# A change to a kernel

A Trainium2 kernel in Tile for eight cores. Each change is traced through the code before it is run; then its result is given, and at the end why.

## The inputs

From the reference program:

~~~python
D_MODEL = 1024
BATCH = 1
SEQ = 1024
DEPTH = 1
CTX_LEN = 256
GRID_W = 64
ATTN_HEADS = 4
ATTN_HEAD_DIM = 64
ATTN_V_DIM = 2 * ATTN_HEAD_DIM
ATTN_QK_W = ATTN_HEADS * 2 * ATTN_HEAD_DIM
ATTN_V_W = ATTN_HEADS * ATTN_V_DIM
CONV_W = 512
CONV_K = 3
MIX_W = ATTN_V_W + CONV_W
PROJ_W = 2 * ATTN_QK_W + ATTN_V_W + 3 * CONV_W
Q_BLOCK = 128
ROPE_BASE = 10000.0
ROT_AXIS = ATTN_HEAD_DIM // 2
N_EXPERTS = 16
CAP_FACTOR = 2
D_EXPERT = 1024
EPS = 1e-6
kernel_name = "hybrid_diffattn_shortconv_ecmoe_dit"
_drawn_inputs = setup_float32
def setup_float32(seed: int = 0) -> dict:
    key = jax.random.key(0)
    ks = jax.random.split(key, 24)
    f32 = jnp.float32
    nrm = lambda k, shape, s: jax.random.normal(k, shape, f32) * s
    gain = lambda k: 1.0 + 0.05 * jax.random.normal(k, (DEPTH, D_MODEL), f32)
    return {
        "x": nrm(ks[0], (BATCH, SEQ, D_MODEL), 1.0),
        "c": nrm(ks[1], (BATCH, D_MODEL), 1.0),
        "ctx": nrm(ks[2], (BATCH, CTX_LEN, D_MODEL), 1.0),
        "c_ctx": nrm(ks[3], (D_MODEL,), 1.0),
        "w_ada": nrm(ks[4], (DEPTH, D_MODEL, 6 * D_MODEL), 0.5 * D_MODEL ** -0.5),
        "b_ada": nrm(ks[5], (DEPTH, 6 * D_MODEL), 0.01),
        "norm_pre_mix": gain(ks[6]),
        "norm_post_mix": gain(ks[7]),
        "norm_pre_ffn": gain(ks[8]),
        "norm_post_ffn": gain(ks[9]),
        "w_in": nrm(ks[10], (DEPTH, D_MODEL, PROJ_W), D_MODEL ** -0.5),
        "conv_w": nrm(ks[11], (DEPTH, CONV_K, CONV_W), CONV_K ** -0.5),
        "lambda_q1": nrm(ks[12], (DEPTH, ATTN_HEAD_DIM), 0.1),
        "lambda_k1": nrm(ks[13], (DEPTH, ATTN_HEAD_DIM), 0.1),
        "lambda_q2": nrm(ks[14], (DEPTH, ATTN_HEAD_DIM), 0.1),
        "lambda_k2": nrm(ks[15], (DEPTH, ATTN_HEAD_DIM), 0.1),
        "subln_g": 1.0 + 0.05 * jax.random.normal(ks[16], (DEPTH, ATTN_V_DIM), f32),
        "w_out": nrm(ks[17], (DEPTH, MIX_W, D_MODEL), MIX_W ** -0.5),
        "w_router": nrm(ks[18], (DEPTH, D_MODEL, N_EXPERTS), D_MODEL ** -0.5),
        "w_gate": nrm(ks[19], (DEPTH, N_EXPERTS, D_MODEL, D_EXPERT), D_MODEL ** -0.5),
        "w_up": nrm(ks[20], (DEPTH, N_EXPERTS, D_MODEL, D_EXPERT), D_MODEL ** -0.5),
        "w_down": nrm(ks[21], (DEPTH, N_EXPERTS, D_EXPERT, D_MODEL), D_EXPERT ** -0.5),
    }
def setup_float32(seed=0):
    import zlib
    import numpy as np
    out = dict(_drawn_inputs(seed))
    spreads = {}
    factors = {'norm_post_ffn': 3.813,
     'lambda_q1': 2.726,
     'lambda_q2': 8.0,
     'lambda_k2': 3.059,
     'subln_g': 3.413}
    for name, (base, spread) in spreads.items():
        noise = np.random.default_rng([zlib.crc32(name.encode()), seed]).standard_normal(out[name].shape)
        drawn = base * np.exp(spread * noise) if base else spread * noise
        out[name] = __import__('jax').numpy.asarray(drawn.astype(out[name].dtype))
    for name, factor in factors.items():
        out[name] = (out[name] * factor).astype(out[name].dtype)
    return out
def setup_inputs():
    return {k: jnp.asarray(v).astype(jnp.bfloat16) for k, v in setup_float32(0).items()}
~~~

## The kernel

This version passes the check below. Parts that the changes do not touch are left out, as marked.

~~~python
import math
import numpy as np
from concourse import mybir, bass
dt = mybir.dt
AX = mybir.AxisListType.X
ALU = mybir.AluOpType
AF = mybir.ActivationFunctionType
BF, FH, F32 = dt.bfloat16, dt.float16, dt.float32
M8 = ("core_a", "core_b", "hbm")
M4 = ("core_a", "core_b")
EPS = 1e-6
def input_shard_spec():
    return {
# ... lines 14 to 17 left out
        "b_ada": (None, M8),
        "conv_w": (None, None, M4),
    }
def _consts():
    p = np.arange(128)
    ident = np.eye(128)
    R = np.zeros((128, 128))
    for m in range(128):
        b = m % 64
        blk = b // 16
        src, sg = (m + 16, -1.0) if blk in (0, 2) else (m - 16, 1.0)
        R[src, m] = sg
    tri = (p[:, None] < p[None, :]).astype(np.float64)
    ones = np.ones((128, 128))
    iota = np.tile(np.arange(128) - 1000.0, (128, 1))
    mask = np.zeros((128, 4))
# ... lines 34 to 40 stand in the diff
    inv = 10000.0 ** (-np.arange(0, 32, 2) / 32.0)
    ar = row[:, None] * inv[None]
    ac = col[:, None] * inv[None]
    ang = np.concatenate([ar, ar, ac, ac], -1)
    cs = np.stack([np.cos(ang), np.sin(ang)], 0).transpose(0, 2, 1)
    cs = np.concatenate([cs, cs], 1).transpose(1, 0, 2)
    E = np.zeros((48, 16, 128))
# ... lines 48 to 50 left out
    return (c16, np.ascontiguousarray(cs).astype(np.float16), E.reshape(48, 2048).astype(np.float16),
            ident.astype(np.float32))
def kernel(tc, ins, outs):
    nc = tc.nc
    out = outs[0]
    G = [list(range(8))]
    V, S, P, T, D = nc.vector, nc.scalar, nc.gpsimd, nc.tensor, nc.sync
    c16_np, cs_np, e48_np, idf_np = _consts()
    c16_d = nc.inline_tensor(c16_np, name="cst16")
# ... lines 60 to 65 stand in the diff
    with tc.sbuf_pool(name="sb", bufs=1) as sb, tc.sbuf_pool(name="wk", bufs=2) as wk, \
            tc.psum_pool(name="pa", bufs=2) as pa, tc.psum_pool(name="pb", bufs=2) as pb, \
            tc.psum_pool(name="pc", bufs=2) as pc:
        def A(name):
            return pa.tile([128, 1024], F32, name=name, tag="a")
        def B(name):
            return pb.tile([128, 512], F32, name=name, tag="b")
        def C(name):
# ... lines 74 to 188 stand in the diff
                T.transpose(ptb[:, k, :], xn[:, i, k * 128:(k + 1) * 128], identb[:])
            dst = xT[:, :, 1 + i * 128:1 + (i + 1) * 128] if i < 8 else xcT[:, :, (i - 8) * 128:(i - 7) * 128]
            if i % 2 == 0:
# ... lines 192 to 349 stand in the diff
                        T.matmul(ps[:, 0:n1 - n0], lhsT=qf[r0:r0 + 64, qt * 128:(qt + 1) * 128], rhs=kT[r0:r0 + 64, n0:n1],
                                 start=True, stop=True)
                        V.reduce_max(mx3[:, m * 2 + ql, pi:pi + 1], ps[:, 0:n1 - n0], axis=AX)
            for m in range(2):
                V.reduce_max(mxp[:, m * 64 + 2 * qh:m * 64 + 2 * qh + 2], mx3[:, 2 * m:2 * m + 2, :], axis=AX)
            pmt = B("pmt")
            pmtb = pmt[:].bitcast(BF)[:, 0:128]
            T.transpose(pmtb, mxp[:], identb[:])
# ... lines 358 to 364 stand in the diff
                    kt = kp * 2 + k2
                    for m in range(2):
                        r0 = m * 64
                        T.matmul(st[:, m * 512 + k2 * 256:m * 512 + (k2 + 1) * 256], lhsT=kT[r0:r0 + 64, kt * 128:(kt + 1) * 128],
                                 rhs=qf[r0:r0 + 64, qh * 256:(qh + 1) * 256], start=True, stop=False)
                    for m in range(2):
                        r0 = m * 64
# ... lines 372 to 405 stand in the diff
            cc.wait_inc(cc.sems[0], inc, acquire=[rec[:]])
        gcol = sb.tile([128, 2, 8], F32, name="gcol")
        V.tensor_tensor(gcol[:, 0, :], mv[:, 16:24, 0], cols[:, 39:47], op=ALU.mult)
        V.tensor_tensor(gcol[:, 1, :], mv[:, 40:48, 0], cols[:, 47:55], op=ALU.mult)
        G12 = sb.tile([128, 2, 1024], FH, name="G12")
        for g in range(2):
            dg = sb.tile([128, 8, 128], FH, name="dg", tag=("ds1", "ds2")[g])
            for k in range(8):
                V.tensor_scalar(dg[:, k], ident, gcol[:, g, k:k + 1], None, op0=ALU.mult)
            pgx = A("pgx")
            for hf in range(2):
                T.matmul(pgx[:, hf * 512:(hf + 1) * 512], lhsT=ones, rhs=dg[:, hf * 4:(hf + 1) * 4].rearrange("p a b -> p (a b)"),
                         start=True, stop=True)
            S.copy(G12[:, g], pgx[:])
        s2 = sb.tile([128, 8], F32, name="s2v")
        V.scalar_tensor_tensor(s2[:], mv[:, 32:40, 0], 1.0, cols[:, 30:38], op0=ALU.add, op1=ALU.mult)
        sh2 = sb.tile([128, 8], F32, name="sh2v")
        V.tensor_copy(sh2[:], mv[:, 24:32, 0])
        wrs = sb.tile([128, 8, 16], F32, name="wrs")
        V.tensor_tensor(wrs[:], wr[:], s2[:].unsqueeze(2).broadcast_to([128, 8, 16]), op=ALU.mult)
        wrf = sb.tile([128, 8, 16], F32, name="wrf")
        V.tensor_copy(wrf[:], wr[:])
        sh2b = sb.tile([128, 8, 128], F32, name="sh2b", tag="t4y")
        V.tensor_copy(sh2b[:], sh2[:].unsqueeze(2).broadcast_to([128, 8, 128]))
        pbe = B("pbe")
        for k in range(8):
            T.matmul(pbe[:, 0:16], lhsT=sh2b[:, k], rhs=wrf[:, k], start=k == 0, stop=k == 7)
        be = sb.tile([128, 16], F32, name="be")
        V.tensor_copy(be[:], pbe[:, 0:16])
        pmx = A("pmx")
        for hf in range(2):
            for j in range(8):
                a_, hh = divmod(j, 4)
                T.matmul(pmx[:, hf * 512:(hf + 1) * 512], lhsT=rec[:, a_, 2 * hh:2 * hh + 2, :].rearrange("p r t -> p (r t)"),
                         rhs=wo[:, j, hf * 512:(hf + 1) * 512], start=j == 0, stop=j == 7)
        sm = sb.tile([128, 1], F32, name="sm")
        S.activation(junk[:], pmx[:], AF.Square, accum_out=sm[:])
        rm = sb.tile([128, 1], F32, name="rm")
        rms_rstd(rm[:], sm[:], 1024)
        ht = sb.tile([128, 1024], F32, name="ht", tag="t4y")
        hh_ = sb.tile([128, 1024], F32, name="hh", tag="t4h")
        V.scalar_tensor_tensor(ht[:], pmx[:], rm[:], G12[:, 0], op0=ALU.mult, op1=ALU.mult)
        V.tensor_tensor(hh_[:], ht[:], xown[:], op=ALU.add)
        hb = sb.tile([128, 1024], BF, name="hb", tag="kt")
        V.tensor_copy(hb[:], hh_[:])
        hall = sb.tile([128, 8, 1024], BF, name="hall", tag="s1")
        with tc.collective(replica_groups=G, shared_outs=[hall[:]], sems=1) as cc:
            inc = cc.remote_dma_broadcast_einops(hall[:], hb[:], remote_sem=cc.sems[0], repeat="R p f -> S p R f")
            cc.wait_inc(cc.sems[0], inc, acquire=[hall[:]])
        sh_ = sb.tile([128, 1], F32, name="ssh")
# ... lines 456 to 464 stand in the diff
        hT = sb.tile([128, 8, 128], F32, name="hT", tag="t4y")
        S.copy(hT[:].rearrange("p a b -> p (a b)"), pht[:])
        pl = B("pl")
        for k in range(8):
            T.matmul(pl[:, 0:16], lhsT=hT[:, k], rhs=wrs[:, k], start=k == 0, stop=k == 7)
        lg = sb.tile([128, 16], F32, name="lg")
        V.scalar_tensor_tensor(lg[:], pl[:, 0:16], pay2[:, 16:17], be[:], op0=ALU.mult, op1=ALU.add)
        nm = sb.tile([128, 1], F32, name="nm")
        V.tensor_reduce(nm[:], lg[:], axis=AX, op=ALU.max, negate=True)
        ex = sb.tile([128, 16], F32, name="ex")
        es = sb.tile([128, 1], F32, name="es")
        S.activation(ex[:], lg[:], AF.Exp, bias=nm[:], accum_out=es[:])
        V.reciprocal(es[:], es[:])
        V.tensor_scalar(pay2[:, 0:16], ex[:], es[:], None, op0=ALU.mult)
        b3 = sb.tile([128, 3, 16], BF, name="b3")
        r1 = sb.tile([128, 16], F32, name="r1")
        r2 = sb.tile([128, 16], F32, name="r2")
        V.tensor_copy(b3[:, 0], pay2[:, 0:16])
        V.tensor_tensor(r1[:], pay2[:, 0:16], b3[:, 0], op=ALU.subtract)
        V.tensor_copy(b3[:, 1], r1[:])
        V.tensor_tensor(r2[:], r1[:], b3[:, 1], op=ALU.subtract)
        V.tensor_copy(b3[:, 2], r2[:])
        pt3 = B("pt3")
        pt3b = pt3[:].bitcast(BF)[0:48, 0:128]
        T.transpose(pt3b, b3[:].rearrange("p a b -> p (a b)"), identb[:])
        V.tensor_copy(pay2[0:48, 20:84].bitcast(BF), pt3b)
        affr = sb.tile([128, 8, 84], F32, name="affr", tag="snd")
        with tc.collective(replica_groups=G, shared_outs=[affr[:]], sems=1) as cc:
            inc = cc.remote_dma_broadcast_einops(affr[:], pay2[:], remote_sem=cc.sems[0], repeat="R p f -> S p R f")
            cc.wait_inc(cc.sems[0], inc, acquire=[affr[:]])
        a2 = sb.tile([128, 2, 8], F32, name="a2")
        V.tensor_copy(a2[:], affr[:, :, bass.ds(pid * 2, 2)].rearrange("p r e -> p e r"))
# ... lines 497 to 500 left out
        affT = sb.tile([48, 8, 128], BF, name="affT")
        V.tensor_copy(affT[:], affr[0:48, :, 20:84].bitcast(BF))
        sel = sb.tile([128, 2, 8], FH, name="sel")
        NB = 4
        arow2 = sb.tile([128, 2, 1024], F32, name="arow2", tag="s6")
        for e in range(2):
            par_ = A("parow")
# ... lines 508 to 515 left out
            cmp_ = sb.tile([128, 8, NB * 128], BF, name="cmp", tag="cmp")
# ... lines 517 to 532 left out
        T.matmul(ppv, lhsT=tri, rhs=sel[:], start=True, stop=False)
        T.matmul(ppv, lhsT=ones, rhs=inc_[:, :, 0:8], start=False, stop=True)
# ... lines 535 to 546 left out
        for k in range(8):
# ... lines 548 to 551 left out
            V.tensor_scalar(xsT[:, k], pxs[:, 0:256], s2[:, k:k + 1], sh2[:, k:k + 1], op0=ALU.mult, op1=ALU.add)
        yo = sb.tile([128, 2, 2, 1024], BF, name="yo", tag="s6")
        yb, OT = yo[:, 0], yo[:, 1]
        for e in range(2):
            hTe = sb.tile([128, 8, 128], BF, name="hTe", tag=f"hte{e}")
            for fq in range(2):
                pgt = B("pgt")
                put = C("put")
# ... lines 560 to 567 left out
                sl_ = sb.tile([128, 512], F32, name="sl", tag=("sl0", "sl1")[fq])
                S.activation(sl_[:], pgt[:], AF.Silu)
                V.tensor_tensor(hTe[:, fq * 4:(fq + 1) * 4].rearrange("p a b -> p (a b)"), sl_[:], put[:], op=ALU.mult)
            py = A("py")
            for hf in range(2):
                for f in range(8):
                    T.matmul(py[:, hf * 512:(hf + 1) * 512], lhsT=hTe[:, f], rhs=wd[e][:, f, hf * 512:(hf + 1) * 512],
                             start=f == 0, stop=f == 7)
            S.copy(yb[:, e, 0:512], py[:, 0:512])
            V.tensor_copy(yb[:, e, 512:1024], py[:, 512:1024])
            po_ = B("poT")
            pob = po_[:].bitcast(BF)
            for i in range(8):
                T.transpose(pob[:, i * 128:(i + 1) * 128], OHg[:, e, i], identb[:])
            V.tensor_copy(OT[:, e], pob)
        snd2 = sb.tile([128, 8, 1024], BF, name="snd2", tag="s1")
        for i in range(8):
            pf = A("pf")
            for hf in range(2):
                for e in range(2):
                    T.matmul(pf[:, hf * 512:(hf + 1) * 512], lhsT=OT[:, e, i * 128:(i + 1) * 128],
                             rhs=yb[:, e, hf * 512:(hf + 1) * 512], start=e == 0, stop=e == 1)
            S.copy(snd2[:, i, 0:512], pf[:, 0:512])
            V.tensor_copy(snd2[:, i, 512:1024], pf[:, 512:1024])
        ff = sb.tile([128, 1024], BF, name="ff", tag="ds1")
# ... lines 593 to 598 stand in the diff
        rms_rstd(rf[:], sf[:], 1024)
        ht2 = sb.tile([128, 1024], F32, name="ht2", tag="t4y")
        V.scalar_tensor_tensor(ht2[:], ff[:], rf[:], G12[:, 1], op0=ALU.mult, op1=ALU.mult)
        ob = sb.tile([128, 1024], BF, name="ob", tag="ds2")
        V.tensor_tensor(ob[:], ht2[:], hh_[:], op=ALU.add)
        oall = sb.tile([128, 8, 1024], BF, name="oall", tag="s7")
        with tc.collective(replica_groups=G, shared_outs=[oall[:]], sems=1) as cc:
            inc = cc.remote_dma_broadcast_einops(oall[:], ob[:], remote_sem=cc.sems[0], repeat="R p f -> S p R f")
            cc.wait_inc(cc.sems[0], inc, acquire=[oall[:]])
        D.dma_start(out=out[0].rearrange("(r p) f -> p r f", p=128), in_=oall[:])
~~~

## The check

Each version is built for the chip and then run in the instruction-level simulator with its race detector on. The run must end, and the outputs must be finite and agree with the reference within bounds. A version can fail by a data race, a semaphore race, a deadlock, NaN or inf, wrong values, a read of memory that it has not written, or a refusal by the build. The simulator fills memory that was never written with NaN and refuses most reads of bytes that still belong to an earlier tile. Tile gives a tile its slot at its first write; tiles of one tag take their slots in the order in which the code first writes them, while other ready work may be reordered; a deadlock over slots is found when the kernel is built.

## Change 1, to the kernel above

~~~diff
--- before.py
+++ after.py
@@ -34,7 +34,7 @@
     for q in range(128):
         if q % 64 < 4:
             mask[q, q % 64] = 1.0
-    c16 = np.concatenate([ident, R, tri, ones, iota, mask, np.zeros((128, 4))], 1).astype(np.float16)
+    c16 = np.concatenate([ident, R, tri, ones, iota, mask, np.tile(np.array([0.0, 1.0, 1.0, 0.0]), (128, 1))], 1).astype(np.float16)
     rows = 16
     row = np.repeat(np.arange(rows), 64).astype(np.float64)
     col = np.tile(np.arange(64), rows).astype(np.float64)
@@ -60,6 +60,9 @@
     cs_d = nc.inline_tensor(cs_np, name="cstrope")
     e48_d = nc.inline_tensor(e48_np, name="cste48")
     idf_d = nc.inline_tensor(idf_np, name="cstidf")
+    def after(late, early):
+        tc.add_manual_dep(late.ins, early.ins.name, mybir.DependencyInfo(mybir.DependencyClass.Sync, mybir.DependencyReason.DATA),
+                          reason="issue order")
     pid = nc.partition_id()
     h = pid // 2
     par = pid % 2
@@ -74,115 +77,115 @@
             return pc.tile([128, 512], F32, name=name, tag="c")
         vec = sb.tile([64, 128], BF, name="vec")
         V.memset(vec[:], 0.0)
-        D.dma_start(out=vec[0:8, :], in_=ins["c"][0, :].rearrange("(k p) -> k p", p=128))
-        D.dma_start(out=vec[8:16, :], in_=ins["c_ctx"][:].rearrange("(k p) -> k p", p=128))
-        D.dma_start(out=vec[16:22, :], in_=ins["b_ada"][0, :].rearrange("(k p) -> k p", p=128))
-        D.dma_start(out=vec[22:30, :], in_=ins["norm_pre_mix"][0, :].rearrange("(k p) -> k p", p=128))
-        c16 = sb.tile([128, 648], FH, name="c16")
-        D.dma_start(out=c16[:], in_=c16_d[:, :])
         s2t = sb.tile([128, 8192], BF, name="s2t", tag="s2")
         wada = s2t[:, 0:6144].rearrange("p (k n) -> p k n", k=8)
         xcT = s2t[:, 6144:8192].rearrange("p (k n) -> p k n", k=8)
+        c16 = sb.tile([128, 648], FH, name="c16")
+        S.dma_start(out=vec[0:8, :], in_=ins["c"][0, :].rearrange("(k p) -> k p", p=128))
+        S.dma_start(out=vec[8:16, :], in_=ins["c_ctx"][:].rearrange("(k p) -> k p", p=128))
+        D.dma_start(out=c16[:, 0:128], in_=c16_d[:, 0:128])
         wsrc = ins["w_ada"][0].rearrange("(k p) n -> p k n", p=128)
-        D.dma_start(out=wada[:, 0:4], in_=wsrc[:, 0:4])
-        D.dma_start(out=wada[:, 4:8], in_=wsrc[:, 4:8])
+        for k in range(0, 8, 2):
+            D.dma_start(out=wada[:, k:k + 2], in_=wsrc[:, k:k + 2])
         xown = sb.tile([128, 1024], BF, name="xown")
         D.dma_start(out=xown[:], in_=ins["x"][0, bass.ds(pid * 128, 128), :])
+        S.dma_start(out=vec[16:22, :], in_=ins["b_ada"][0, :].rearrange("(k p) -> k p", p=128))
+        S.dma_start(out=vec[22:30, :], in_=ins["norm_pre_mix"][0, :].rearrange("(k p) -> k p", p=128))
         S.dma_start(out=vec[30:38, :], in_=ins["norm_pre_ffn"][0, :].rearrange("(k p) -> k p", p=128))
         S.dma_start(out=vec[38:39, :], in_=ins["subln_g"][:, :])
         S.dma_start(out=vec[39:47, :], in_=ins["norm_post_mix"][0, :].rearrange("(k p) -> k p", p=128))
         S.dma_start(out=vec[47:55, :], in_=ins["norm_post_ffn"][0, :].rearrange("(k p) -> k p", p=128))
         S.dma_start(out=vec[55:58, :], in_=ins["conv_w"][0, :, :])
+        lam4 = sb.tile([128, 4, 64], BF, name="lam4")
         xn = sb.tile([128, 10, 1024], BF, name="xn", tag="s1")
-        for i in range(0, 8, 2):
-            D.dma_start(out=xn[:, i:i + 2], in_=ins["x"][0, i * 128:(i + 2) * 128, :].rearrange("(i p) d -> p i d", p=128))
-        D.dma_start(out=xn[:, 8:10], in_=ins["ctx"][0].rearrange("(i p) d -> p i d", p=128))
         wraw = sb.tile([128, 8, 6, 128], BF, name="wraw", tag="s3")
         wi = ins["w_in"][0].rearrange("(k p) (s n) -> p k s n", p=128, n=512)
-        for s in (1, 0, 2, 3, 4, 5):
-            D.dma_start(out=wraw[:, :, s, :], in_=wi[:, :, s, bass.ds(h * 128, 128)])
-        cs = sb.tile([128, 2, 1024], FH, name="cs", tag="cmp")
-        S.dma_start(out=cs[:], in_=cs_d[:, :, :])
-        cso = sb.tile([128, 2, 8, 64], FH, name="cso", tag="sl0")
-        cs_v = cs_d[:, :, :].rearrange("p a (c t) -> p a c t", t=128)
-        for a_ in range(2):
-            D.dma_start(out=cso[:, a_], in_=cs_v[:, a_, :, bass.ds(par * 64, 64)])
+        def load_x(i):
+            return D.dma_start(out=xn[:, i:i + 2], in_=ins["x"][0, i * 128:(i + 2) * 128, :].rearrange("(i p) d -> p i d", p=128))
+        def load_w(s):
+            return D.dma_start(out=wraw[:, :, s, :], in_=wi[:, :, s, bass.ds(h * 128, 128)])
+        load_x(0)
+        load_x(2)
+        gated = [load_x(4), load_x(6)]
+        load_w(1)
+        D.dma_start(out=c16[:, 128:648], in_=c16_d[:, 128:648])
+        load_w(0)
+        D.dma_start(out=xn[:, 8:10], in_=ins["ctx"][0].rearrange("(i p) d -> p i d", p=128))
+        cs = sb.tile([128, 2, 1088], FH, name="cs", tag="cmp")
+        D.dma_start(out=cs[:, :, 0:1024], in_=cs_d[:, :, :])
+        for s in (2, 4, 5, 3):
+            load_w(s)
+        for j, nme in enumerate(("lambda_q1", "lambda_k1", "lambda_q2", "lambda_k2")):
+            D.dma_start(out=lam4[:, j, :], in_=ins[nme][0:1, :].broadcast_to([128, 64]))
         e48 = sb.tile([48, 256], FH, name="e48")
         D.dma_start(out=e48[:], in_=e48_d[:, bass.ds(pid * 256, 256)])
         idf = sb.tile([128, 128], F32, name="idf")
         D.dma_start(out=idf[:], in_=idf_d[:, :])
-        lam4 = sb.tile([128, 4, 64], BF, name="lam4")
-        for j, nme in enumerate(("lambda_q1", "lambda_k1", "lambda_q2", "lambda_k2")):
-            S.dma_start(out=lam4[:, j, :], in_=ins[nme][0:1, :].broadcast_to([128, 64]))
         wr = sb.tile([128, 8, 16], BF, name="wr")
-        S.dma_start(out=wr[:], in_=ins["w_router"][0].rearrange("(k p) e -> p k e", p=128))
+        D.dma_start(out=wr[:], in_=ins["w_router"][0].rearrange("(k p) e -> p k e", p=128))
         wo = sb.tile([128, 8, 1024], BF, name="wo", tag="s7")
-        D.dma_start(out=wo[:], in_=ins["w_out"][0].rearrange("(k p) n -> p k n", p=128))
+        for k in range(0, 8, 2):
+            D.dma_start(out=wo[:, k:k + 2], in_=ins["w_out"][0].rearrange("(k p) n -> p k n", p=128)[:, k:k + 2])
         wg, wu, wd = [], [], []
         def load_experts():
             for e in range(2):
                 for lst, nm, tags in ((wg, "w_gate", (None, "s3")), (wu, "w_up", (None, "s4")), (wd, "w_down", ("s2", "s5"))):
                     w_ = sb.tile([128, 8, 1024], BF, name=f"{nm}{e}", tag=tags[e] or f"{nm}{e}")
                     lst.append(w_)
-                    for kk in range(0, 8, 4):
-                        D.dma_start(out=w_[:, kk:kk + 4], in_=ins[nm][0, e, kk * 128:(kk + 4) * 128, :].rearrange("(k p) f -> p k f", p=128))
+                    for kk in range(0, 8, 2):
+                        i_ = D.dma_start(out=w_[:, kk:kk + 2], in_=ins[nm][0, e, kk * 128:(kk + 2) * 128, :].rearrange("(k p) f -> p k f", p=128))
+                        if len(chunks) >= 2:
+                            after(i_, chunks[-2])
+                        chunks.append(i_)
+        chunks = []
         ident, Rm, tri, ones, iota, mask = (c16[:, 0:128], c16[:, 128:256], c16[:, 256:384], c16[:, 384:512],
                                             c16[:, 512:640], c16[:, 640:644])
         identb = sb.tile([128, 128], BF, name="identb")
         V.tensor_copy(identb[:], ident)
-        negh = sb.tile([128, 1], F32, name="negh")
-        V.memset(negh[:], -0.5)
-        posh = sb.tile([128, 16], F32, name="posh")
-        V.memset(posh[:], 0.5)
-        neghw = sb.tile([128, 16], F32, name="neghw")
-        V.memset(neghw[:], -0.5)
+        epst = sb.tile([128, 1], F32, name="epst")
+        V.memset(epst[:], EPS)
         negones = sb.tile([128, 128], BF, name="negones")
-        V.memset(negones[:], -1.0)
+        P.memset(negones[:], -1.0)
         onesb = sb.tile([128, 1], BF, name="onesb")
-        V.memset(onesb[:], 1.0)
-        def rms_rstd(dst, ssq, n):
-            m = wk.tile([128, 1], F32, name="ms", tag="ms")
-            V.tensor_scalar(m[:], ssq, 1.0 / n, EPS, op0=ALU.mult, op1=ALU.add)
-            P.tensor_tensor(dst, m[:], negh[:], op=ALU.pow)
+        P.memset(onesb[:], 1.0)
+        def rms_rstd(dst, ssq, n, w=1):
+            m = sb.tile([128, w], F32, name=f"ms{nc_[0]}")
+            nc_[0] += 1
+            S.activation(m[:], ssq, AF.Ln, bias=epst[:], scale=1.0 / n)
+            S.activation(dst, m[:], AF.Exp, scale=-0.5)
+        nc_ = [0]
         pv = B("pv")
-        pvb = pv[:].bitcast(BF)[:, 0:64]
-        T.transpose(pvb, vec[:], identb[0:64, 0:64])
+        pvb = pv[:].bitcast(BF)[:, 0:16]
+        T.transpose(pvb, vec[0:16, :], identb[0:16, 0:16])
+        csil = sb.tile([128, 2, 8], FH, name="csil")
+        S.activation(csil[:].rearrange("p a b -> p (a b)"), pvb, AF.Silu)
+        S.preload_act_table_set("natural_log_exp_and_others")
+        pv2 = B("pv2")
+        pv2b = pv2[:].bitcast(BF)[:, 0:64]
+        T.transpose(pv2b, vec[:], identb[0:64, 0:64])
         cols = sb.tile([128, 64], F32, name="cols")
-        V.tensor_copy(cols[:], pvb)
-        csil = sb.tile([128, 2, 8], FH, name="csil")
-        S.activation(csil[:].rearrange("p a b -> p (a b)"), cols[:, 0:16], AF.Silu)
+        V.tensor_copy(cols[:], pv2b)
         pm = B("pm")
-        for j in range(6):
-            for k in range(8):
-                T.matmul(pm[:, 2 * j:2 * j + 2], lhsT=wada[:, k, j * 128:(j + 1) * 128], rhs=csil[:, :, k],
-                         start=k == 0, stop=k == 7)
+        for k in range(8):
+            for j in range(6):
+                last_pm = T.matmul(pm[:, 2 * j:2 * j + 2], lhsT=wada[:, k, j * 128:(j + 1) * 128], rhs=csil[:, :, k],
+                                   start=k == 0 and j == 0, stop=k == 7, skip_group_check=True)
+        for g_ in gated:
+            after(g_, last_pm)
         pay = sb.tile([128, 14], F32, name="pay")
         V.memset(pay[:, 13:14], 0.0)
+        junk = sb.tile([128, 1024], BF, name="junk")
+        S.activation(junk[:], xown[:], AF.Square, accum_out=pay[:, 12:13])
         V.tensor_tensor(pay[:, 0:12].rearrange("p (j v) -> p j v", v=2), pm[:, 0:12].rearrange("p (j v) -> p j v", v=2),
                         cols[:, 16:22].unsqueeze(2).broadcast_to([128, 6, 2]), op=ALU.add)
-        junk = sb.tile([128, 1024], BF, name="junk")
-        S.activation(junk[:], xown[:], AF.Square, accum_out=pay[:, 12:13])
         modr = sb.tile([128, 8, 14], F32, name="modr")
         with tc.collective(replica_groups=G, shared_outs=[modr[:]], sems=1) as cc:
             inc = cc.remote_dma_broadcast_einops(modr[:], pay[:], remote_sem=cc.sems[0], repeat="R p f -> S p R f")
             cc.wait_inc(cc.sems[0], inc, acquire=[modr[:]])
-        mod = sb.tile([128, 8, 12], F32, name="mod")
-        V.tensor_copy(mod[:], modr[:, :, 0:12])
-        mv = mod[:].rearrange("p r (j v) -> p (r j) v", v=2)
-        ss = sb.tile([128, 10], F32, name="ss")
-        V.tensor_copy(ss[:, 0:8], modr[:, :, 12])
-        for i in range(2):
-            S.activation(junk[:], xn[:, 8 + i], AF.Square, accum_out=ss[:, 8 + i:9 + i])
-        msx = sb.tile([128, 10], F32, name="msx")
-        V.tensor_scalar(msx[:], ss[:], 1.0 / 1024, EPS, op0=ALU.mult, op1=ALU.add)
-        std = sb.tile([128, 10], F32, name="std")
-        rstd = sb.tile([128, 10], F32, name="rstd")
-        P.tensor_tensor(std[:], msx[:], posh[:, 0:10], op=ALU.pow)
-        P.tensor_tensor(rstd[:], msx[:], neghw[:, 0:10], op=ALU.pow)
-        xT = sb.tile([128, 8, 1028], BF, name="xT", tag="s4")
-        V.memset(xT[:, :, 0:1], 0.0)
-        V.memset(xT[:, :, 1025:1028], 0.0)
-        for i in range(10):
+        xT = sb.tile([128, 8, 1092], BF, name="xT", tag="s4")
+        P.memset(xT[:, :, 0:1], 0.0)
+        P.memset(xT[:, :, 1025:1092], 0.0)
+        def xpose(i):
             pt = B(f"xt{i}") if i % 2 == 0 else C(f"xt{i}")
             ptb = pt[:].bitcast(BF).rearrange("p (k t) -> p k t", k=8)
             for k in range(8):
@@ -192,158 +195,121 @@
                 V.tensor_copy(dst, ptb)
             else:
                 S.copy(dst, ptb)
-        xo = sb.tile([128, 8, 8, 66], BF, name="xo", tag="s6")
-        for k in range(8):
-            src = xT[:, k, bass.ds(par * 64, 960 + 2)]
-            P.tensor_copy(xo[:, k, 0:7], src[:, 0:896].rearrange("p (c t) -> p c t", t=128)[:, :, 0:66])
-            P.tensor_copy(xo[:, k, 7], src[:, 896:962])
+        for i in range(4):
+            xpose(i)
+        mod = sb.tile([128, 8, 12], F32, name="mod")
+        V.tensor_copy(mod[:], modr[:, :, 0:12])
+        mv = mod[:].rearrange("p r (j v) -> p (r j) v", v=2)
+        ss = sb.tile([128, 10], F32, name="ss")
+        rstd = sb.tile([128, 10], F32, name="rstd")
+        rms_rstd(rstd[:, 0:8], modr[:, :, 12], 1024, 8)
         s1 = sb.tile([128, 8, 2], F32, name="s1")
         V.scalar_tensor_tensor(s1[:], mv[:, 8:16, :], 1.0, cols[:, 22:30].unsqueeze(2).broadcast_to([128, 8, 2]),
                                op0=ALU.add, op1=ALU.mult)
         shv = sb.tile([128, 8, 2], FH, name="shv")
         V.tensor_copy(shv[:], mv[:, 0:8, :])
         s5t = sb.tile([128, 8192], FH, name="s5t", tag="s5")
-        wp = s5t[:, 0:6144].rearrange("p (k s n) -> p k s n", k=8, s=6)
-        wc = s5t[:, 6144:8192].rearrange("p (k s n) -> p k s n", k=8, s=2)
-        pbx = A("pbx")
-        pbc = B("pbc")
-        wr2 = wraw[:].rearrange("p k s n -> p k (s n)")
-        for lo, hi in ((0, 512), (512, 768)):
+        wp = s5t[:, 0:6144].rearrange("p (s k n) -> p s k n", k=8, s=6)
+        wc = s5t[:, 6144:8192].rearrange("p (s k n) -> p s k n", k=8, s=2)
+        wr2 = wraw[:].rearrange("p k s n -> p s k n")
+        def scale_w(s, v=0):
+            dst = wp[:, s] if v == 0 else wc[:, s - 1]
+            V.tensor_tensor(dst, wr2[:, s], s1[:, :, v:v + 1].broadcast_to([128, 8, 128]), op=ALU.mult)
+        def scale_w1(s, v=0):
             for k in range(8):
-                T.matmul(pbx[0:1, lo:hi], lhsT=shv[:, k, 0:1], rhs=wr2[:, k, lo:hi], start=k == 0, stop=k == 7)
-        for k in range(8):
-            T.matmul(pbc[0:1, 0:256], lhsT=shv[:, k, 1:2], rhs=wr2[:, k, 128:384], start=k == 0, stop=k == 7)
-        for k in range(8):
-            V.tensor_scalar(wp[:, k, 0:3].rearrange("p s n -> p (s n)"), wr2[:, k, 0:384], s1[:, k, 0:1], None, op0=ALU.mult)
-            V.tensor_scalar(wc[:, k].rearrange("p s n -> p (s n)"), wr2[:, k, 128:384], s1[:, k, 1:2], None, op0=ALU.mult)
-        for k in range(8):
-            V.tensor_scalar(wp[:, k, 3:6].rearrange("p s n -> p (s n)"), wr2[:, k, 384:768], s1[:, k, 0:1], None, op0=ALU.mult)
-        brow = sb.tile([1, 768], FH, name="brow")
-        S.copy(brow[:], pbx[0:1, 0:768])
-        bcrow = sb.tile([1, 256], FH, name="bcrow")
-        S.copy(bcrow[:], pbc[0:1, 0:256])
-        dstd = sb.tile([128, 10, 128], FH, name="dstd", tag="ds1")
+                dst = wp[:, s, k] if v == 0 else wc[:, s - 1, k]
+                V.tensor_scalar(dst, wr2[:, s, k], s1[:, k, v:v + 1], None, op0=ALU.mult)
+        scale_w1(1)
         drstd = sb.tile([128, 10, 128], FH, name="drstd", tag="ds2")
-        for i in range(10):
-            V.tensor_scalar(dstd[:, i], ident, std[:, i:i + 1], None, op0=ALU.mult)
+        for i in range(8):
             V.tensor_scalar(drstd[:, i], ident, rstd[:, i:i + 1], None, op0=ALU.mult)
-        stdr = sb.tile([1, 1284], FH, name="stdr", tag="hte1")
-        rsb = sb.tile([128, 1284], FH, name="rsb", tag="hte0")
-        for t_ in (stdr, rsb):
-            V.memset(t_[:, 0:1], 0.0)
-            V.memset(t_[:, 1025:1028], 0.0)
-        for dsrc, dst, np_ in ((dstd, stdr, 1), (drstd, rsb, 128)):
-            px = A("px")
-            for hf in range(2):
-                T.matmul(px[0:np_, hf * 512:(hf + 1) * 512], lhsT=ones[:, 0:np_],
-                         rhs=dsrc[:, hf * 4:(hf + 1) * 4].rearrange("p i t -> p (i t)"), start=True, stop=True)
-            pxc = B("pxc")
-            T.matmul(pxc[0:np_, 0:256], lhsT=ones[:, 0:np_], rhs=dsrc[:, 8:10].rearrange("p i t -> p (i t)"), start=True, stop=True)
-            S.copy(dst[0:np_, 1:1025], px[0:np_, 0:1024])
-            S.copy(dst[0:np_, 1028:1284], pxc[0:np_, 0:256])
-        stdo = sb.tile([1, 8, 66], FH, name="stdo")
-        rso = sb.tile([128, 8, 66], FH, name="rso")
-        for srct, dstt in ((stdr, stdo), (rsb, rso)):
-            src = srct[:, bass.ds(par * 64, 962)]
-            V.tensor_copy(dstt[:, 0:7], src[:, 0:896].rearrange("p (c t) -> p c t", t=128)[:, :, 0:66])
-            V.tensor_copy(dstt[:, 7], src[:, 896:962])
+        rsb = sb.tile([128, 1348], FH, name="rsb", tag="hte0")
+        P.memset(rsb[:, 0:1], 0.0)
+        P.memset(rsb[:, 1025:1092], 0.0)
+        px = A("px")
+        for hf in range(2):
+            T.matmul(px[:, hf * 512:(hf + 1) * 512], lhsT=ones,
+                     rhs=drstd[:, hf * 4:(hf + 1) * 4].rearrange("p i t -> p (i t)"), start=True, stop=True)
+        S.copy(rsb[:, 1:1025], px[:])
+        csr = sb.tile([128, 2, 1088], FH, name="csr", tag="csr")
+        for a_ in range(2):
+            V.tensor_tensor(csr[:, a_, 0:1024], cs[:, a_, 0:1024], rsb[:, 1:1025], op=ALU.mult)
+        P.memset(csr[:, :, 1024:1088], 0.0)
+        P.memset(cs[:, :, 1024:1088], 0.0)
+        for i in range(4, 8):
+            xpose(i)
+        scale_w1(0)
+        pbias = B("pbias")
+        bias = sb.tile([128, 12], F32, name="bias")
+        def bias_cols(secs):
+            for s in secs:
+                for k in range(8):
+                    T.matmul(pbias[:, 2 * s:2 * s + 2], lhsT=wr2[:, s, k], rhs=shv[:, k, :],
+                             start=s == secs[0] and k == 0, stop=k == 7, skip_group_check=True)
+            lo, hi = 2 * min(secs), 2 * max(secs) + 2
+            V.tensor_copy(bias[:, lo:hi], pbias[:, lo:hi])
+        bias_cols((0, 1))
+        btk = sb.tile([128, 2, 1024], FH, name="btk", tag="t4h")
+        btq = sb.tile([128, 2, 8, 64], FH, name="btq", tag="sl0")
+        def view(t_, off, w):
+            return t_[:, bass.ds(off, 1024)].rearrange("p (c t) -> p c t", t=128)[:, :, 0:w]
+        P0 = par * 64
+        for a_ in range(2):
+            V.tensor_scalar(btk[:, a_], cs[:, a_, 0:1024], bias[:, 2:3], None, op0=ALU.mult)
+            V.tensor_scalar(btq[:, a_], view(cs[:, a_], P0, 64), bias[:, 0:1], None, op0=ALU.mult)
         kT = sb.tile([128, 1280], FH, name="kT", tag="kt")
-        qT = sb.tile([128, 8, 64], FH, name="qT")
-        kk_ = sb.tile([128, 2, 1024], FH, name="kk", tag="t4y")
-        k16, tk = kk_[:, 0], kk_[:, 1]
-        q16 = sb.tile([128, 8, 64], FH, name="q16")
+        qT = sb.tile([128, 512], FH, name="qT")
+        ab = sb.tile([128, 2, 1024], FH, name="ab", tag="t4y")
+        abq = sb.tile([128, 2, 8, 64], FH, name="abq")
         for hf in range(2):
             pk = B("pk")
-            sl = slice(1 + hf * 512, 1 + (hf + 1) * 512)
             for k in range(8):
-                T.matmul(pk[:], lhsT=wp[:, k, 1], rhs=xT[:, k, sl], start=k == 0, stop=False)
-            T.matmul(pk[:], lhsT=brow[:, 128:256], rhs=stdr[:, sl], start=False, stop=True)
-            V.tensor_tensor(k16[:, hf * 512:(hf + 1) * 512], pk[:], rsb[:, sl], op=ALU.mult)
-        pkc = B("pkc")
-        for k in range(8):
-            T.matmul(pkc[:, 0:256], lhsT=wc[:, k, 0], rhs=xcT[:, k, :], start=k == 0, stop=False)
-        T.matmul(pkc[:, 0:256], lhsT=bcrow[:, 0:128], rhs=stdr[:, 1028:1284], start=False, stop=True)
-        V.tensor_tensor(kT[:, 1024:1280], pkc[:, 0:256], rsb[:, 1028:1284], op=ALU.mult)
+                T.matmul(pk[:], lhsT=wp[:, 1, k], rhs=xT[:, k, 1 + hf * 512:1 + (hf + 1) * 512], start=k == 0, stop=k == 7)
+            sl = slice(hf * 512, (hf + 1) * 512)
+            for a_ in range(2):
+                V.tensor_tensor(ab[:, a_, sl], pk[:], csr[:, a_, sl], op=ALU.mult)
         pq = C("pq")
         pq3 = pq[:].rearrange("p (c t) -> p c t", t=64)
         for k in range(8):
-            T.matmul(pq3, lhsT=wp[:, k, 0], rhs=xo[:, k, :, 1:65], start=k == 0, stop=False)
-        T.matmul(pq3, lhsT=brow[:, 0:128], rhs=stdo[:, :, 1:65], start=False, stop=True)
-        V.tensor_tensor(q16[:], pq3, rso[:, :, 1:65], op=ALU.mult)
+            T.matmul(pq3, lhsT=wp[:, 0, k], rhs=view(xT[:, k], P0 + 1, 64), start=k == 0, stop=k == 7)
+        for a_ in range(2):
+            V.tensor_tensor(abq[:, a_], pq3, view(csr[:, a_], P0, 64), op=ALU.mult)
         for hf in range(2):
             pr = C("pr")
             sl = slice(hf * 512, (hf + 1) * 512)
-            T.matmul(pr[:], lhsT=Rm, rhs=k16[:, sl], start=True, stop=True)
-            V.tensor_tensor(tk[:, sl], k16[:, sl], cs[:, 0, sl], op=ALU.mult)
-            t2 = wk.tile([128, 512], FH, name="t2", tag="t2")
-            V.tensor_tensor(t2[:], pr[:], cs[:, 1, sl], op=ALU.mult)
-            V.tensor_tensor(kT[:, sl], tk[:, sl], t2[:], op=ALU.add)
+            for n_, (l_, r_) in enumerate(((ident, btk[:, 0, sl]), (Rm, btk[:, 1, sl]), (ident, ab[:, 0, sl]), (Rm, ab[:, 1, sl]))):
+                T.matmul(pr[:], lhsT=l_, rhs=r_, start=n_ == 0, stop=n_ == 3)
+            S.copy(kT[:, sl], pr[:])
         prq = C("prq")
-        T.matmul(prq[:], lhsT=Rm, rhs=q16[:].rearrange("p c t -> p (c t)"), start=True, stop=True)
-        tq = wk.tile([128, 8, 64], FH, name="tq", tag="t2")
-        V.tensor_tensor(tq[:], q16[:], cso[:, 0], op=ALU.mult)
-        t2q = wk.tile([128, 8, 64], FH, name="t2q", tag="t2")
-        V.tensor_tensor(t2q[:], prq[:].rearrange("p (c t) -> p c t", t=64), cso[:, 1], op=ALU.mult)
-        V.tensor_tensor(qT[:], tq[:], t2q[:], op=ALU.add)
-        qf = qT[:].rearrange("p c t -> p (c t)")
-        vv = sb.tile([128, 10, 130], FH, name="vv", tag="sl1")
-        V.memset(vv[:, :, 128:130], 1.0)
-        for i in range(10):
-            pvv = C("pvv")
-            for k in range(8):
-                if i < 8:
-                    T.matmul(pvv[:, 0:128], lhsT=xT[:, k, 1 + i * 128:1 + (i + 1) * 128], rhs=wp[:, k, 2], start=k == 0, stop=False)
-                else:
-                    T.matmul(pvv[:, 0:128], lhsT=xcT[:, k, (i - 8) * 128:(i - 7) * 128], rhs=wc[:, k, 1], start=k == 0, stop=False)
-            if i < 8:
-                T.matmul(pvv[:, 0:128], lhsT=stdr[:, 1 + i * 128:1 + (i + 1) * 128], rhs=brow[:, 256:384], start=False, stop=True)
-            else:
-                T.matmul(pvv[:, 0:128], lhsT=stdr[:, 1028 + (i - 8) * 128:1028 + (i - 7) * 128], rhs=bcrow[:, 128:256], start=False, stop=True)
-            S.activation(vv[:, i, 0:128], pvv[:, 0:128], AF.Copy, scale=rstd[:, i:i + 1])
-        snd = sb.tile([128, 8, 2, 64], FH, name="snd", tag="snd")
-        gx = sb.tile([128, 4, 8, 66], FH, name="gx", tag="t4h")
-        gcn, xcn, gbn, uu = gx[:, 0], gx[:, 1], gx[:, 2, :, 0:64], gx[:, 3]
-        for s, dstt in ((4, gcn), (5, xcn)):
-            for hf in range(2):
-                pg = C("pg")
-                pg3 = pg[:, 0:264].rearrange("p (c t) -> p c t", t=66)
-                for k in range(8):
-                    T.matmul(pg3, lhsT=wp[:, k, s], rhs=xo[:, k, hf * 4:(hf + 1) * 4, :], start=k == 0, stop=False)
-                T.matmul(pg3, lhsT=brow[:, s * 128:(s + 1) * 128], rhs=stdo[:, hf * 4:(hf + 1) * 4, :], start=False, stop=True)
-                V.tensor_tensor(dstt[:, hf * 4:(hf + 1) * 4, :], pg3, rso[:, hf * 4:(hf + 1) * 4, :], op=ALU.mult)
-        pgb = C("pgb")
-        pgb3 = pgb[:].rearrange("p (c t) -> p c t", t=64)
-        for k in range(8):
-            T.matmul(pgb3, lhsT=wp[:, k, 3], rhs=xo[:, k, :, 1:65], start=k == 0, stop=False)
-        T.matmul(pgb3, lhsT=brow[:, 384:512], rhs=stdo[:, :, 1:65], start=False, stop=True)
-        V.tensor_tensor(gbn, pgb3, rso[:, :, 1:65], op=ALU.mult)
-        P.tensor_tensor(uu, gcn, xcn, op=ALU.mult)
-        yy = sb.tile([128, 2, 8, 64], F32, name="yy", tag="t4y")
-        y0, y1 = yy[:, 0], yy[:, 1]
-        P.tensor_scalar(y0, uu[:, :, 0:64], cols[:, 55:56], None, op0=ALU.mult)
-        V.scalar_tensor_tensor(y1, uu[:, :, 1:65], cols[:, 56:57], y0, op0=ALU.mult, op1=ALU.add)
-        V.scalar_tensor_tensor(y0, uu[:, :, 2:66], cols[:, 57:58], y1, op0=ALU.mult, op1=ALU.add)
-        P.tensor_tensor(snd[:, :, 1, :], y0, gbn, op=ALU.mult)
-        load_experts()
-        lp = sb.tile([128, 2, 64], F32, name="lp")
-        V.tensor_tensor(lp[:], lam4[:, 0::2, :], lam4[:, 1::2, :], op=ALU.mult)
-        ls = sb.tile([128, 2], F32, name="ls")
-        V.reduce_sum(ls[:], lp[:], axis=AX)
-        le = sb.tile([128, 2], F32, name="le")
-        S.activation(le[:], ls[:], AF.Exp)
-        nlam = sb.tile([128, 1], F32, name="nlam")
-        lam_init = 0.8 - 0.6 * math.exp(-0.3 * 0)
-        V.scalar_tensor_tensor(nlam[:], le[:, 1:2], -lam_init, le[:, 0:1], op0=ALU.add, op1=ALU.subtract)
-        sg = sb.tile([128, 1], F32, name="sg")
-        V.tensor_scalar(sg[:], cols[:, 38:39], 1.0 - lam_init, None, op0=ALU.mult)
+        for n_, (l_, r_) in enumerate(((ident, btq[:, 0]), (Rm, btq[:, 1]), (ident, abq[:, 0]), (Rm, abq[:, 1]))):
+            T.matmul(prq[:], lhsT=l_, rhs=r_.rearrange("p c t -> p (c t)"), start=n_ == 0, stop=n_ == 3)
+        S.copy(qT[:], prq[:])
+        qf = qT[:]
+        for i in range(2):
+            S.activation(junk[:], xn[:, 8 + i], AF.Square, accum_out=ss[:, 8 + i:9 + i])
+        rms_rstd(rstd[:, 8:10], ss[:, 8:10], 1024, 2)
+        for i in range(8, 10):
+            V.tensor_scalar(drstd[:, i], ident, rstd[:, i:i + 1], None, op0=ALU.mult)
+        pxc = C("pxc")
+        T.matmul(pxc[:, 0:256], lhsT=ones, rhs=drstd[:, 8:10].rearrange("p i t -> p (i t)"), start=True, stop=True)
+        S.copy(rsb[:, 1092:1348], pxc[:, 0:256])
+        scale_w1(1, 1)
+        for i in range(8, 10):
+            xpose(i)
+        pkc = B("pkc")
+        for k in range(8):
+            T.matmul(pkc[:, 0:256], lhsT=wc[:, 0, k], rhs=xcT[:, k, :], start=k == 0, stop=k == 7)
+        kc_ = sb.tile([128, 256], FH, name="kc")
+        V.tensor_tensor(kc_[:], pkc[:, 0:256], rsb[:, 1092:1348], op=ALU.mult)
+        V.tensor_scalar(kT[:, 1024:1280], kc_[:], bias[:, 3:4], None, op0=ALU.add)
         PT = sb.tile([128, 2, 5, 1024], FH, name="PT", tag="s1")
-        for qh in range(2):
+        def pass1(qh):
             mxp = sb.tile([128, 128], BF, name=f"mxp{qh}")
-            V.memset(mxp[:], 0.0)
+            P.memset(mxp[:], 0.0)
             mx3 = sb.tile([128, 4, 3], F32, name=f"mx3{qh}")
-            for ql in range(2):
-                qt = qh * 2 + ql
-                for pi, (n0, n1) in enumerate(((0, 512), (512, 1024), (1024, 1280))):
+            for pi, (n0, n1) in enumerate(((0, 512), (512, 1024), (1024, 1280))):
+                for ql in range(2):
+                    qt = qh * 2 + ql
                     for m in range(2):
                         ps = B("ps1")
                         r0 = m * 64
@@ -358,7 +324,10 @@
             mxr = sb.tile([128, 2, 128], BF, name=f"mxr{qh}")
             V.tensor_tensor(mxr[:], pmtb.unsqueeze(1).broadcast_to([128, 2, 128]),
                             mask[:, 2 * qh:2 * qh + 2].unsqueeze(2).broadcast_to([128, 2, 128]), op=ALU.mult)
-            mxf = mxr[:].rearrange("p a b -> p (a b)")
+            return mxr[:].rearrange("p a b -> p (a b)")
+        snd = sb.tile([128, 8, 2, 64], FH, name="snd", tag="snd")
+        def pass2(qh, mxf):
+            po = [C("po"), C("po")]
             for kp in range(5):
                 st = A("st")
                 for k2 in range(2):
@@ -372,34 +341,106 @@
                         T.matmul(st[:, m * 512 + k2 * 256:m * 512 + (k2 + 1) * 256], lhsT=negones[r0:r0 + 64, :],
                                  rhs=mxf[r0:r0 + 64, :], start=False, stop=True)
                 S.activation(PT[:, qh, kp], st[:], AF.Exp, scale=0.125)
+                for k2 in range(2):
+                    kt = kp * 2 + k2
+                    for ql in range(2):
+                        for m in range(2):
+                            off = m * 512 + k2 * 256 + ql * 128
+                            T.matmul(po[ql][:, m * 256:m * 256 + 129], lhsT=PT[:, qh, kp, off:off + 128], rhs=vv[:, kt, 0:129],
+                                     start=kt == 0 and m == 0, stop=kt == 9, skip_group_check=True)
             for ql in range(2):
                 qt = qh * 2 + ql
-                ov = []
-                for m in range(2):
-                    po = C("po")
-                    for kt in range(10):
-                        off = m * 512 + (kt % 2) * 256 + ql * 128
-                        T.matmul(po[:, 0:129], lhsT=PT[:, qh, kt // 2, off:off + 128], rhs=vv[:, kt, 0:129],
-                                 start=kt == 0, stop=kt == 9)
-                    ov.append(po)
+                p_ = po[ql]
                 rc = sb.tile([128, 2], F32, name=f"rc{qt}")
-                V.reciprocal(rc[:, 0:1], ov[0][:, 128:129])
-                V.reciprocal(rc[:, 1:2], ov[1][:, 128:129])
+                V.reciprocal(rc[:], p_[:].rearrange("p (m f) -> p m f", m=2)[:, :, 128])
                 V.tensor_scalar(rc[:, 1:2], rc[:, 1:2], nlam[:], None, op0=ALU.mult)
                 o0 = wk.tile([128, 128], F32, name="o0", tag="o0")
-                S.activation(o0[:], ov[0][:, 0:128], AF.Copy, scale=rc[:, 0:1])
+                S.activation(o0[:], p_[:, 0:128], AF.Copy, scale=rc[:, 0:1])
                 o1 = wk.tile([128, 128], F32, name="o1", tag="o1")
-                V.scalar_tensor_tensor(o1[:], ov[1][:, 0:128], rc[:, 1:2], o0[:], op0=ALU.mult, op1=ALU.add)
+                V.scalar_tensor_tensor(o1[:], p_[:, 256:384], rc[:, 1:2], o0[:], op0=ALU.mult, op1=ALU.add)
                 so = wk.tile([128, 1], F32, name="so", tag="so")
                 S.activation(junk[:, 0:128], o1[:], AF.Square, accum_out=so[:])
                 ro = wk.tile([128, 1], F32, name="ro", tag="ro")
                 rms_rstd(ro[:], so[:], 128)
                 on = wk.tile([128, 128], FH, name="on", tag="on")
                 V.tensor_scalar(on[:], o1[:], ro[:], None, op0=ALU.mult)
-                pot = C("pot")
+                pot = B("pot")
                 poth = pot[:].bitcast(FH)[:, 0:128]
                 T.transpose(poth, on[:], ident)
                 V.tensor_scalar(snd[:, 2 * qt:2 * qt + 2, 0, :], poth.rearrange("p (c t) -> p c t", t=64), sg[:], None, op0=ALU.mult)
+        mxf0 = pass1(0)
+        shb = sb.tile([128, 2, 8, 128], FH, name="shb", tag="t4y")
+        for v_ in range(2):
+            P.tensor_copy(shb[:, v_], shv[:, :, v_:v_ + 1].broadcast_to([128, 8, 128]))
+        scale_w1(2)
+        scale_w1(2, 1)
+        pbv = C("pbv")
+        for v_ in range(2):
+            for k in range(8):
+                T.matmul(pbv[:, v_ * 128:(v_ + 1) * 128], lhsT=shb[:, v_, k], rhs=wr2[:, 2, k], start=k == 0 and v_ == 0, stop=k == 7,
+                         skip_group_check=True)
+        bvb = sb.tile([128, 2, 128], FH, name="bvb")
+        S.copy(bvb[:].rearrange("p a b -> p (a b)"), pbv[:, 0:256])
+        vv = sb.tile([128, 10, 130], FH, name="vv", tag="sl1")
+        P.memset(vv[:, :, 128:130], 1.0)
+        for i in range(10):
+            pvv = C("pvv")
+            for k in range(8):
+                if i < 8:
+                    T.matmul(pvv[:, 0:128], lhsT=xT[:, k, 1 + i * 128:1 + (i + 1) * 128], rhs=wp[:, 2, k], start=k == 0, stop=k == 7)
+                else:
+                    T.matmul(pvv[:, 0:128], lhsT=xcT[:, k, (i - 8) * 128:(i - 7) * 128], rhs=wc[:, 1, k], start=k == 0, stop=k == 7)
+            S.activation(vv[:, i, 0:128], pvv[:, 0:128], AF.Copy, scale=rstd[:, i:i + 1])
+            P.tensor_tensor(vv[:, i, 0:128], vv[:, i, 0:128], bvb[:, 0 if i < 8 else 1], op=ALU.add)
+        lp = sb.tile([128, 2, 64], F32, name="lp")
+        P.tensor_tensor(lp[:], lam4[:, 0::2, :], lam4[:, 1::2, :], op=ALU.mult)
+        ls = sb.tile([128, 2], F32, name="ls")
+        V.reduce_sum(ls[:], lp[:], axis=AX)
+        le = sb.tile([128, 2], F32, name="le")
+        S.activation(le[:], ls[:], AF.Exp)
+        nlam = sb.tile([128, 1], F32, name="nlam")
+        lam_init = 0.8 - 0.6 * math.exp(-0.3 * 0)
+        V.scalar_tensor_tensor(nlam[:], le[:, 1:2], -lam_init, le[:, 0:1], op0=ALU.add, op1=ALU.subtract)
+        sg = sb.tile([128, 1], F32, name="sg")
+        V.tensor_scalar(sg[:], cols[:, 38:39], 1.0 - lam_init, None, op0=ALU.mult)
+        mxf1 = pass1(1)
+        pass2(0, mxf0)
+        for s in (4, 5, 3):
+            scale_w1(s)
+        pbias = B("pbias2")
+        bias_cols((3, 4, 5))
+        gx = sb.tile([128, 4, 8, 66], FH, name="gx", tag="t4h")
+        gcn, xcn, gbn, uu = gx[:, 0], gx[:, 1], gx[:, 2, :, 0:64], gx[:, 3]
+        for s, dstt in ((4, gcn), (5, xcn)):
+            pg = A("pg")
+            for hf in range(2):
+                pg3 = pg[:, hf * 512:hf * 512 + 264].rearrange("p (c t) -> p c t", t=66)
+                for k in range(8):
+                    if hf == 0:
+                        rhs = view(xT[:, k], P0, 66)[:, 0:4, :]
+                    else:
+                        rhs = view(xT[:, k], P0, 66)[:, 4:8, :]
+                    T.matmul(pg3, lhsT=wp[:, s, k], rhs=rhs, start=k == 0, stop=k == 7)
+            pgv = pg[:].rearrange("p (h x) -> p h x", h=2)[:, :, 0:264].rearrange("p h (c t) -> p h c t", t=66)
+            V.tensor_tensor(dstt.rearrange("p (h c) t -> p h c t", h=2), pgv,
+                            view(rsb, P0, 66).rearrange("p (h c) t -> p h c t", h=2), op=ALU.mult)
+        pgb = C("pgb")
+        pgb3 = pgb[:].rearrange("p (c t) -> p c t", t=64)
+        for k in range(8):
+            T.matmul(pgb3, lhsT=wp[:, 3, k], rhs=view(xT[:, k], P0 + 1, 64), start=k == 0, stop=k == 7)
+        V.tensor_tensor(gbn, pgb3, view(rsb, P0 + 1, 64), op=ALU.mult)
+        P.tensor_scalar(xcn, xcn, bias[:, 10:11], None, op0=ALU.add)
+        V.scalar_tensor_tensor(uu, gcn, bias[:, 8:9], xcn, op0=ALU.add, op1=ALU.mult)
+        P.tensor_tensor(uu[:, 0, 0:1], uu[:, 0, 0:1], c16[:, bass.ds(644 + par * 2, 1)], op=ALU.mult)
+        P.tensor_tensor(uu[:, 7, 65:66], uu[:, 7, 65:66], c16[:, bass.ds(645 + par * 2, 1)], op=ALU.mult)
+        yy = sb.tile([128, 2, 8, 64], F32, name="yy", tag="t4y")
+        y0, y1 = yy[:, 0], yy[:, 1]
+        V.tensor_scalar(y0, uu[:, :, 0:64], cols[:, 55:56], None, op0=ALU.mult)
+        V.scalar_tensor_tensor(y1, uu[:, :, 1:65], cols[:, 56:57], y0, op0=ALU.mult, op1=ALU.add)
+        V.scalar_tensor_tensor(y0, uu[:, :, 2:66], cols[:, 57:58], y1, op0=ALU.mult, op1=ALU.add)
+        V.scalar_tensor_tensor(snd[:, :, 1, :], gbn, bias[:, 6:7], y0, op0=ALU.add, op1=ALU.mult)
+        load_experts()
+        pass2(1, mxf1)
         rec = sb.tile([128, 2, 8, 64], FH, name="rec", tag="sl0")
         with tc.collective(replica_groups=G, shared_outs=[rec[:]], sems=1) as cc:
             inc = cc.remote_dma_broadcast_einops(rec[:], snd[:], remote_sem=cc.sems[0], rearrange="R p S a f -> S p a R f")
@@ -456,9 +497,7 @@
         S.activation(junk[:], hh_[:], AF.Square, accum_out=sh_[:])
         pay2 = sb.tile([128, 84], F32, name="pay2")
         V.memset(pay2[:], 0.0)
-        m2 = sb.tile([128, 1], F32, name="m2")
-        V.tensor_scalar(m2[:], sh_[:], 1.0 / 1024, EPS, op0=ALU.mult, op1=ALU.add)
-        P.tensor_tensor(pay2[:, 16:17], m2[:], negh[:], op=ALU.pow)
+        rms_rstd(pay2[:, 16:17], sh_[:], 1024)
         pht = A("pht")
         for k in range(8):
             T.transpose(pht[:, k * 128:(k + 1) * 128], hh_[:, k * 128:(k + 1) * 128], idf[:])
@@ -593,6 +632,7 @@
         with tc.collective(replica_groups=G, shared_outs=[ff[:]], shared_ins=[snd2[:]], sems=1) as cc:
             inc = cc.remote_dma_broadcast_einops(ff[:], snd2[:], remote_sem=cc.sems[0], reduce="R p S f -> S p f", op=ALU.add)
             cc.wait_inc(cc.sems[0], inc, acquire=[ff[:]], acquire_for_writing=[snd2[:]])
+        S.preload_act_table_set("natural_log_exp_and_others")
         sf = sb.tile([128, 1], F32, name="sf")
         S.activation(junk[:], ff[:], AF.Square, accum_out=sf[:])
         rf = sb.tile([128, 1], F32, name="rf")
~~~

### Trace

1. Hunks in diff order.
 - c16: the last four columns become 0,1,1,0.
 - `after` adds a manual Sync edge.
 - Loads: rows of `vec` go to S; `c16`, `wada`, `wo` and the experts load in pieces; `gated` x loads; `cs` grows to 1088 columns (tag cmp); `cso` goes.
 - `rms_rstd` becomes Ln and Exp on S; `pv` splits into `pv` and `pv2`; `pm` loops k outside j.
 - `xT` grows to 1092 columns; `xo`, `stdr`, `stdo`, `rso`, `brow`, `bcrow`, `dstd` go; `view` replaces the copies.
 - `wp`, `wc` are stored section first; `pbias`, `csr`, `btk`, `btq`, `ab`, `abq` are new.
 - Attention splits into `pass1` and `pass2`, with two maps in one `po` bank; V bias comes through `bvb`.
 - The convolution moves after `pass2(0)`; its edge mask comes from c16.
 - `pay2` uses `rms_rstd`; a table preload stands before `sf`.

2. Edge mask. `c16[:, bass.ds(644 + par * 2, 1)]` reads column 644 (0) for par 0 and 646 (1) for par 1; the 645 form reads 645 (1) and 647 (0). For par 0, `uu[:, 0, 0:1]` is token -1, so 0 is right. For par 1, `uu[:, 7, 65:66]` is token 7*128+64+64 = 1024, so 0 is right. Column 647 is the last of 648, loaded by the DMA of `c16[:, 128:648]`.

3. Does the backward edge `after(g_, last_pm)` close a cycle? The x loads for blocks 4 to 7 wait for `pm`. `pm` needs `wada` (D, issued before the gated loads), `csil` (vec rows 0..15 on S, `identb` from `c16[:, 0:128]`, issued earlier on D), and a B slot. `pv` and `pv2` take the two slots; `pm` waits for `pv`, freed by the Silu. `pv2` needs vec rows loaded on S only. Later D loads that sit behind the gated ones feed nothing before `last_pm`. No cycle. `after(i_, chunks[-2])` points from each expert chunk to one two back, all forward; `chunks = []` runs before `load_experts()`.

4. PSUM bits with shared banks. `pm` starts only at k=0, j=0; that clears the whole bank's bits for four quadrants, so j=1..5 at k=0 find clear bits and overwrite, and k=1..7 add. `pbias`: secs (0,1) start at s=0, (3,4,5) at s=3. `load_w(1)` is issued before `load_w(0)`: could section 1's matmuls be put ahead of the starting one? Two TensorE instructions on one bank keep queue order under Tile, so the clearing one stays first, and the Trainium skill's PSUM page says matmul writes land in issue order. `po[ql]`: m=0 fills 0:129, m=1 fills 256:385 of 512; only kt=0, m=0 starts; kt=9 is last. That page names this idiom, first_mm on the first matmul of the bank only with disjoint columns, as working. `[:, :, 128]` after the split in two picks 128 and 384, the two sums. `pbv` has the same form. `pg` halves lie in two banks.

5. Window bounds. `view(t_, off, w)` takes 1024 columns from `off`. `cs`, `csr`: 64+1024 = 1088, exact. `xT`: off at most 65, end 1089 of 1092; columns 0 and 1025:1092 are memset, 1:1025 written by `xpose(0..7)`. `rsb`: end 1089; 0, 1:1025 and 1025:1092 are written, ctx at 1092:1348. `w`=66 at P0 gives tokens -1..64 of each block; P0+1 with 64 gives tokens 0..63. Tails of `cs` and `csr` are memset on P. Nothing unwritten is read. `pgv`, its destination and the `rsb` window all have free shape [2,4,66]; they match.

6. Arithmetic of K. Before: k·cos + (Rᵀk)·sin. Now: ident·(k·cos) + Rᵀ(k·sin). R exchanges rows 16 apart inside blocks 0/1 and 2/3, and `ang` is `[ar, ar, ac, ac]`, so paired rows share the sine and the two agree. k = pk·rstd + bias; `ab` carries pk·rstd·cs through `csr`, `btk` carries bias·cs. Bias columns are 2s+v: q 0, k 2, ctx k 3, gb 6, gc 8, xc 10; each use matches. The old std row times rstd equals one, so the result stands. V adds `bvb[:, 0]` or `bvb[:, 1]` after the rstd scale, likewise. `wc[:, s - 1]` is 0 for k and 1 for v, as read.

7. Slots and tags. t4y: `ab`, `shb`, `yy`, `sh2b`; `ab` is last read by `pr`, `shb` by `pbv`, both before the next writer. t4h: `btk` (4096 B), `gx` (4224), `hh`. s1: `xn` is last read by `xpose(9)` and the ctx squares, before `PT`. s5, s4, s3: the last readers of `s5t`, `xT` and `wraw` precede `load_experts()`. `pgb` then waits for `po[0]`. In B, `pmt` is read by `mxr` inside `pass1`. No slot loop.

8. Names read before they exist? `vv`, `nlam`, `sg` are closure names of `pass2`, bound before `pass2(0, mxf0)`. `pbias` is rebound before `bias_cols((3, 4, 5))`, and the closure sees it. `nc_` is bound before the first `rms_rstd` call.

9. Space, delta in bytes. Removed: brow 1536, bcrow 512, stdo and rso 2112, q16 1024, t2 2048, s6 256, hte1 520, ds1 512, small ones about 224: 8744. Added: csr 4352, abq 2048, kc 512, bvb 512, s4 1024, hte0 128, small ones 120: 8696. The change is about zero, a few tens of bytes with padding. The absolute total cannot be formed, since tiles are in left-out lines.

10. Legality. P touches only SBUF: memsets, `shb`, `vv` plus `bvb`, `xcn`, `uu`, `lp`. Every DVE operation on PSUM has one PSUM input. `pvb` is a bf16 PSUM read by S, which the PSUM page permits. Transposes give 16 and 64 bf16 columns, even and aligned. All paired SBUF inputs of V start at partition 0. The new kind of operand is a register-offset moving operand on PE, `view(xT[:, k], P0 + 1, 64)`; the Trainium skill does not forbid it, and its steps lie on the free axis, with partitions in dim 0. Whether the builder takes it, and the names `preload_act_table_set` and `skip_group_check`, cannot be read here.

11. Ln and Exp. (ss/n + EPS) is positive, so Ln is finite, and exp(-0.5·ln) is the rstd. `epst` is memset on V before use. `pay2[:]` is zeroed, then column 16 written by S; Tile orders that pair. The ScalarE page puts Ln and Exp in one set and the accuracy, at some hundred ULP, is far below bf16 rounding.

12. Weighing. No fault was reached. The riskiest new access is the shared-bank accumulation in `po`, closed by `start=kt == 0 and m == 0` with disjoint columns and queue order; next the backward edge on `gated`, closed by `wada` and `c16[:, 0:128]` being issued ahead of it. What stays open is builder acceptance of dynamic PE operands. A pass is forecast.

Verdict before the run: it passes the check (chance of passing: 84 in 100).

### Result

The version deadlocked.

~~~text
concourse.bass_interp.DeadlockException: Deadlock detected!
Tile s1_295 (needed by I-296, InstTensorScalarPtr from kernel.py::207) is waiting for a slot of tag 's1' (without tag= or offset=, a tile's tag is its name) of pool 'sb' (bufs=1); all of that tag's slots are held by xn_137.
Tile rec_1151 (needed by I-1152, InstRemoteDMABroadcastHostgenTriggerAnt from kernel.py::445) is waiting for a slot of tag 'sl0' of pool 'sb' (bufs=1); all of that tag's slots are held by btq_397.
Tile dg_1173 (needed by I-1174, InstTensorScalarPtr from kernel.py::455) is waiting for a slot of tag 'ds2' of pool 'sb' (bufs=1); all of that tag's slots are held by drstd_308.
Tile w_down0_1003 (needed by I-1004, InstDMACopy from kernel.py::136) is waiting for a slot of tag 's2' of pool 'sb' (bufs=1); all of that tag's slots are held by s2t_118.
If the tiles on a line above must be live at the same time, raise bufs= for their tag or give some of them another tag.
Core 0, ins I-300, InstTensorScalarPtr from kernel.py::221 deadlocked waiting for instruction I-296, InstTensorScalarPtr from kernel.py::207 to complete in instruction I-300
Core 0, ins I-301, InstTensorScalarPtr from kernel.py::221 deadlocked waiting for instruction I-296, InstTensorScalarPtr from kernel.py::207 to complete in instruction I-301
Core 0, ins I-370, InstTensorScala
~~~

## Why change 1 failed

Another version passed the same check. Against the failing version:

~~~diff
--- before.py
+++ after.py
@@ -203,7 +203,7 @@
         ss = sb.tile([128, 10], F32, name="ss")
         rstd = sb.tile([128, 10], F32, name="rstd")
         rms_rstd(rstd[:, 0:8], modr[:, :, 12], 1024, 8)
-        s1 = sb.tile([128, 8, 2], F32, name="s1")
+        s1 = sb.tile([128, 8, 2], F32, name="s1v")
         V.scalar_tensor_tensor(s1[:], mv[:, 8:16, :], 1.0, cols[:, 22:30].unsqueeze(2).broadcast_to([128, 8, 2]),
                                op0=ALU.add, op1=ALU.mult)
         shv = sb.tile([128, 8, 2], FH, name="shv")
~~~

The line `s1 = sb.tile([128, 8, 2], F32, name="s1")` has no `tag=` or `offset=`, and by the message a tile without either takes its name as its tag. So it joins tag 's1' of pool 'sb' (bufs=1), whose one slot is held by `xn` (`tag="s1"`).

The tile needs that slot at its first write, I-296, the `V.scalar_tensor_tensor(s1[:], ...)`. The slot comes free only after the last readers of `xn`. Those include `xpose(8)` and `xpose(9)`, which now stand after the K and Q projections. `pk` needs `wp[:, 1, k]`, which `scale_w1(1)` computes from `s1`; I-300 and I-301 in the message wait for I-296. Thus the late transposes stand behind work that needs `s1`, and `s1` waits for those transposes. The message names the held slot and the waits; the code shows which readers of `xn` close the loop. `xpose(8)` writes `xt8` of tag "b", which is first written after the two `pk` tiles of that tag, and `xpose(9)` writes `xt9` of tag "c", which comes after `pq`. The context squares need nothing from `s1`.

The tiles `rec`, `dg` and `w_down0` are listed too, and their waits are consequences: `btq`, `drstd` and `s2t` still have readers stuck behind I-296.

The repair `name="s1v"` gives the tile a tag of its own, which cures the cycle. The old kernel had the same name, but there all ten transposes and the squares of `xn` came before the write of `s1`.

On a chip. The build stops while the instructions are being ordered, so no program exists and nothing reaches a chip.

The trace in hindsight. Step 7 went wrong. It listed "s1: `xn` is last read by `xpose(9)` and the ctx squares, before `PT`" and closed with "No slot loop." It counted only tiles with an explicit `tag="s1"` and assumed that untagged tiles stay apart. The printed `name="s1"` beside `tag="s1"`, together with the moved `xpose(8)`, `xpose(9)` and ctx squares, showed the clash: a third tile between `xn` and `PT` on the one slot, written before the last reads of `xn`, which depend on it.

Step 3's "No cycle." is about the manual edges and the B slots that `pm` needs, and it is true of those; it did not reach tag 's1'.

Step 9's removals add up to 8744 and its additions to 8696 as written; the `s1` tile stands in both versions and changes neither sum. Step 12 named PSUM sharing, the backward edge on `gated` and builder acceptance as the risks; none of them is the reported failure. Its "No fault was reached." and the forecast of a pass rest on step 7's false conclusion.

To carry over. When a change moves readers of a tagged tile later, list every tile of that tag, counting tiles without `tag=` or `offset=` whose `name=` equals it. With bufs=1, check that no reader of the earlier tile depends on the first write of the next.
